# A change to a kernel

A Trainium2 kernel in Tile. Each change is traced through the code before it is run; then its result is given, and at the end why.

## The inputs

From the reference program:

~~~python
D_MODEL = 1024
BATCH = 1
SEQ = 1024
DEPTH = 1
DEC_BATCH = 8
DEC_SEQ = 8
PAST_LEN = 8192
PAGE_SIZE = 128
HEAD_DIM = 64
N_RET_HEADS = 8
RET_WIDTH = N_RET_HEADS * HEAD_DIM
N_SWA_HEADS = 8
N_SWA_KV = 2
SWA_GROUP = N_SWA_HEADS // N_SWA_KV
SWA_WIDTH = N_SWA_HEADS * HEAD_DIM
SWA_KV_WIDTH = N_SWA_KV * HEAD_DIM
MIX_WIDTH = RET_WIDTH + SWA_WIDTH
IN_WIDTH = 4 * RET_WIDTH + SWA_WIDTH + 2 * SWA_KV_WIDTH
D_FF = 4 * D_MODEL
WINDOW = 128
RET_CHUNK = 128
EPS = 1e-6
NEG_INF = -1e30
kernel_name = "hymba_retention_swa_sink_decode_step"
_drawn_inputs = setup_inputs
def setup_inputs(seed: int = 0) -> dict:
    key = jax.random.key(seed)
    ks = jax.random.split(key, 14)
    wb = min(WINDOW, PAST_LEN)
    f32 = jnp.float32
    return {
        "x_prompt": jax.random.normal(ks[0], (BATCH, SEQ, D_MODEL), f32),
        "x_sample": jax.random.normal(ks[1], (DEC_BATCH, DEC_SEQ, D_MODEL), f32),
        "state_ret": 0.5 * jax.random.normal(ks[2], (DEC_BATCH, N_RET_HEADS, HEAD_DIM, HEAD_DIM), f32),
        "cache_swa_k": jax.random.normal(ks[3], (DEC_BATCH, wb, N_SWA_KV, HEAD_DIM), f32),
        "cache_swa_v": jax.random.normal(ks[4], (DEC_BATCH, wb, N_SWA_KV, HEAD_DIM), f32),
        "norm_mix_gain": 1.0 + 0.02 * jax.random.normal(ks[5], (D_MODEL,), f32),
        "w_in": jax.random.normal(ks[6], (D_MODEL, IN_WIDTH), f32) * D_MODEL ** -0.5,
        "q_norm_gain": 1.0 + 0.02 * jax.random.normal(ks[7], (HEAD_DIM,), f32),
        "k_norm_gain": 1.0 + 0.02 * jax.random.normal(ks[8], (HEAD_DIM,), f32),
        "attn_sinks": jax.random.normal(ks[9], (N_SWA_HEADS,), f32),
        "w_out": jax.random.normal(ks[10], (MIX_WIDTH, D_MODEL), f32) * MIX_WIDTH ** -0.5,
        "norm_ffn_gain": 1.0 + 0.02 * jax.random.normal(ks[11], (D_MODEL,), f32),
        "w_up": jax.random.normal(ks[12], (D_MODEL, D_FF), f32) * D_MODEL ** -0.5,
        "w_down": jax.random.normal(ks[13], (D_FF, D_MODEL), f32) * D_FF ** -0.5,
    }
def setup_inputs(seed=0):
    import zlib
    import numpy as np
    out = dict(_drawn_inputs(seed))
    spreads = {}
    factors = {'q_norm_gain': 8.0, 'k_norm_gain': 2.961, 'norm_ffn_gain': 3.255, 'attn_sinks': 8.0}
    for name, (base, spread) in spreads.items():
        noise = np.random.default_rng([zlib.crc32(name.encode()), seed]).standard_normal(out[name].shape)
        drawn = base * np.exp(spread * noise) if base else spread * noise
        out[name] = __import__('jax').numpy.asarray(drawn.astype(out[name].dtype))
    for name, factor in factors.items():
        out[name] = (out[name] * factor).astype(out[name].dtype)
    return out
~~~

## The kernel

This version passes the check below. Parts that the changes do not touch are left out, as marked.

~~~python
from contextlib import ExitStack
import numpy as np
import concourse.bass as bass
import concourse.tile as tile
from concourse import mybir
from concourse._compat import with_exitstack
F32 = mybir.dt.float32
F32R = mybir.dt.float32r
AF = mybir.ActivationFunctionType
ALU = mybir.AluOpType
AX = mybir.AxisListType
PSUM = bass.MemoryType.PSUM
DRAM = bass.MemoryType.DRAM
TC_KW = {"schedule_with_timeline_sim": True}
P = 128
WARM = 18
T = 1088
NB = 8
Q = 272
CH = ((0, 384), (384, 384), (768, 320))
EPS = 1e-6
def tok_tile(t):
    off = 960 if t == 8 else t * 128
    c = min(off // 384, 2)
    return off, c, off - CH[c][0]
@with_exitstack
def hymba_layer(ctx: ExitStack, tc: tile.TileContext, a: dict, o: dict):
    nc = tc.nc
    const = ctx.enter_context(tc.tile_pool(name="const", bufs=1))
    front = ExitStack()
    slots = front.enter_context(tc.tile_pool(name="slots", bufs=1))
    proj = ExitStack()
    hnp = proj.enter_context(tc.tile_pool(name="hn", bufs=1, side="right", reuse_waits="tile"))
    ring = proj.enter_context(tc.tile_pool(name="ring", bufs=2, side="right", reuse_waits="tile"))
    scratch = ctx.enter_context(tc.tile_pool(name="scratch", bufs=1, space=DRAM))
    def slot(i, dt, name):
        return slots.tile([P, 3072], dt, tag=f"s{i}", name=name)
    def slot3(i, dt, name, cw):
        return slot(i, dt, name)[:, : 8 * cw].rearrange("p (k n) -> p k n", k=8)
    def hn_tile(x, c, cw):
        t_ = hnp.tile([P, 8 * cw], F32R, tag=f"hn{x}{c}", name=f"hn{x}{c}")
        return t_.rearrange("p (k n) -> p k n", k=8)
    def cload(name):
        t_ = const.tile(list(a[name].shape), F32, name="c_" + name)
        nc.sync.dma_start(t_, a[name])
        return t_
    def wload(src, kk, name, lo_eng="p", parts=2, after=()):
        hi = ring.tile([P, 2048], F32R, tag="whi", name=name + "_hi")
        lo = ring.tile([P, 2048], F32R, tag="wlo", name=name + "_lo")
        n = 2048 // parts
        after = list(after)
        for h in range(2):
            raw = ring.tile([P, 1024], F32, tag="raw", name=f"{name}_raw{h}", bufs=3)
            for q in range(0, 1024, n):
                nc.sync.dma_start(raw[:, q : q + n], src[:, h * 1024 + q : h * 1024 + q + n])
                if after:
                    load_x(*after.pop(0))
            for q in range(0, 1024, n):
                h_, l_ = (v[:, h * 1024 + q : h * 1024 + q + n] for v in (hi, lo))
                r_ = raw[:, q : q + n]
                nc.scalar.copy(h_, r_)
                eng = nc.vector if lo_eng[(2 * h + q // n) % len(lo_eng)] == "v" else nc.gpsimd
                eng.tensor_tensor(l_, r_, h_.bitcast(F32), ALU.subtract)
        return hi.rearrange("p (k n) -> p k n", k=kk), lo.rearrange("p (k n) -> p k n", k=kk)
    ones = const.tile([P, 64], F32, name="ones")
    nc.vector.memset(ones, 1.0)
    warm = const.tile([P, 1], F32, name="warm")
    nc.scalar.activation(warm, ones[:, 0:1], AF.Silu)
    g_mix = cload("g_mix")
    xs = [slot3(6 + c, F32, f"x{c}", cw) for c, (c0, cw) in enumerate(CH)]
    def load_x(c, k, n):
        c0, cw = CH[c]
        nc.sync.dma_start(
            xs[c][:, k : k + n, :],
            a["xT"][:, 8 * c0 + k * cw : 8 * c0 + (k + n) * cw].rearrange("p (k n) -> p k n", k=n),
        )
# ... lines 77 to 86 left out
    mhalf = const.tile([P, 1], F32, name="mhalf")
    nc.vector.memset(mhalf, -0.5)
    nsinks = const.tile([P, 9], F32, name="nsinks")
    nc.vector.tensor_scalar_mul(nsinks, sinks, -1.0)
    qg8 = const.tile([P, 1], F32, name="qg8")
    nc.vector.tensor_scalar_mul(qg8, qkg[:, 0:1], 0.125)
    halves2 = const.tile([P, 2], F32, name="halves2")
    nc.gpsimd.memset(halves2, 0.0)
    for h in range(2):
        nc.gpsimd.memset(halves2[h * 64 : h * 64 + 64, h : h + 1], 1.0)
    attn = ExitStack()
    nt = attn.enter_context(tc.tile_pool(name="nt", bufs=3))
    qr_d = scratch.tile([P, 4, T], F32, name="qr_d")
    kr_d = scratch.tile([P, 4, T], F32, name="kr_d")
    r_d = scratch.tile([T], F32, name="r_d")
    g_d = scratch.tile([P, 4, T], F32, name="g_d")
    ms_hi_d = scratch.tile([P, 4, T], F32, name="ms_hi_d")
    ms_lo_d = scratch.tile([P, 4, T], F32, name="ms_lo_d")
    mr_hi_d = scratch.tile([P, 4, T], F32, name="mr_hi_d")
    mr_lo_d = scratch.tile([P, 4, T], F32, name="mr_lo_d")
    y_d = scratch.tile([P, 4, 4, 2, Q], F32, name="y_d")
    u_d = [scratch.tile([P, 2, 2, 7, Q], F32, name=f"u_d{g}") for g in range(8)]
    def rsqrt_inplace(ap, n):
        nc.gpsimd.tensor_tensor(ap, ap, mhalf.broadcast_to([P, n]), ALU.pow)
    def split_scaled(src, gain, hi, lo):
        nc.scalar.activation(hi, src, AF.Copy, scale=gain)
        nc.vector.scalar_tensor_tensor(lo, src, gain, hi.bitcast(F32), ALU.mult, ALU.subtract)
    def square_sum(acc, src, k, nm, pool=False):
        cw = src.shape[-1]
        if pool:
            sq = acc if k == 0 else sp.tile([P, 384], F32, tag="qkst", name=f"sq{nm}_{k}")[:, :cw]
            nc.gpsimd.tensor_tensor(sq, src, src, ALU.mult)
            if k:
                nc.gpsimd.tensor_tensor(acc, acc, sq, ALU.add)
            return
        if k == 0:
            nc.scalar.activation(acc, src, AF.Square)
        else:
            sq = nt.tile([P, 512], F32, tag="ntmp", name=f"sq{nm}_{k}")
            nc.scalar.activation(sq[:, :cw], src, AF.Square)
            nc.vector.tensor_tensor(acc, acc, sq[:, :cw], ALU.add)
    def col_sums(out, src, rhs):
        for q in range(0, 128, 32):
            nc.tensor.matmul(out[q : q + 32], src[:, q : q + 32], rhs, start=True, stop=True)
    def inv_rms(acc, offs, rst, nm):
        n = len(offs)
        ps = psB.tile([P, 512], F32, tag="t2", name="psr" + nm)
        for i, r in enumerate(offs):
            col_sums(ps[:, i : i + 1], acc[:, r : r + 128], ones[:, 0:1])
        nc.vector.tensor_scalar(rst, ps[:, :n], 1.0 / 1024.0, EPS, ALU.mult, ALU.add)
        rsqrt_inplace(rst, n)
    def spread(c, rst, rsb):
        c0, cw = CH[c]
        n = min(cw, 1024 - c0) // 128
        nc.sync.dma_start(r_d[c0 : c0 + n * 128].rearrange("(t p) -> p t", p=128), rst[:, :n])
        if c == 2:
            nc.sync.dma_start(r_d[1024:1088].rearrange("(p t) -> p t", t=1), rst[64:128, n : n + 1])
        nc.sync.dma_start(rsb, r_d[c0 : c0 + cw].unsqueeze(0).broadcast_to([P, cw]))
    OFFS = ((0, 128, 256), (0, 128, 256), (0, 128, 192))
    def mm3(ps, lh, ll, rh, rl, first, last, more=False):
        nc.tensor.matmul(ps, lh, rh, start=first, stop=False, skip_group_check=more)
        nc.tensor.matmul(ps, ll, rh, start=False, stop=False, skip_group_check=more)
        nc.tensor.matmul(ps, lh, rl, start=False, stop=last, skip_group_check=more)
    psA = front.enter_context(tc.tile_pool(name="psA", bufs=3, space=PSUM))
    psB = front.enter_context(tc.tile_pool(name="psB", bufs=2, space=PSUM))
    wps = psB.tile([P, 512], F32, tag="t3", name="wps", bufs=1)
    for _ in range(WARM):
# ... lines 154 to 156 left out
    def bank(name):
        pool, tag, n = banks[turn[0] % 8]
        turn[0] += 1
        return pool.tile([P, 512], F32, tag=tag, bufs=n, name=name)
    hn = []
    rst = const.tile([P, 9], F32, name="rst")
    rsb = nt.tile([P, T], F32, tag="rsb", name="rsb", bufs=1)
    for c, (c0, cw) in enumerate(CH):
        hi, lo = hn_tile("h", c, cw), hn_tile("l", c, cw)
        for k in range(8):
            split_scaled(xs[c][:, k, :], g_mix[:, k : k + 1], hi[:, k, :], lo[:, k, :])
        hn.append((hi, lo))
    def proj_tok(t, w, ps):
        _, c, r = tok_tile(t)
        hi, lo = hn[c]
        for k in range(8):
            lh, ll = hi[:, k, r : r + 128], lo[:, k, r : r + 128]
            mm3(ps[:, :256], lh, ll, w[0][:, k, :], w[1][:, k, :], k == 0, k == 7)
        return ps
    sp = attn.enter_context(tc.tile_pool(name="swa", bufs=2))
    def proj_feat(w, j, c, ps):
        cw = CH[c][1]
        for k in range(8):
            lh, ll = (w[i][:, k, j * 128 : j * 128 + 128] for i in range(2))
            mm3(ps[:, :cw], lh, ll, hn[c][0][:, k, :], hn[c][1][:, k, :], k == 0, k == 7)
        return ps
    for c, (c0, cw) in list(enumerate(CH))[:2]:
        for k in range(8):
            square_sum(rsb[:, c0 : c0 + cw], xs[c][:, k, :], k, f"m{c}", c < 2)
# ... lines 186 to 190 left out
    q8 = sp.tile([P, 8, 4, 8], F32, tag="q8", name="q8", bufs=1)
    nc.vector.memset(q8s, 0.0)
    slopes = sp.tile([P, 8], F32, tag="slopes", name="slopes", bufs=1)
    for h in range(8):
        nc.gpsimd.memset(slopes[:, h : h + 1], -(2.0 ** -(h + 1)))
    dtab = sp.tile([P, 256], F32, tag="dtab", name="dtab", bufs=1)
    nslope = sp.tile([P, 1], F32, tag="nslope", name="nslope", bufs=1)
    for d_, s_ in ((dtab, "dtab"), (nslope, "nslope")):
        nc.sync.dma_start(d_, a[s_])
    k8 = sp.tile([P, 192], F32, tag="k8", name="k8", bufs=1)
    v8 = sp.tile([64, 128], F32, tag="v8", name="v8", bufs=1)
    rq = sp.tile([P, 8, 2, 4], F32, tag="rq", name="rq", bufs=1)
    nsl = sp.tile([P, 8, 2, 4], F32, tag="nsl", name="nsl", bufs=1)
    def inv_rms_q(c):
        t_ = slice(3 * c, min(3 * c + 3, 8))
        n = t_.stop - t_.start
        rt8 = rst[:, t_].unsqueeze(2).broadcast_to([P, n, 8])
        rqf, nslf = (v[:, t_].rearrange("p t h j -> p t (h j)") for v in (rq, nsl))
        nc.vector.tensor_tensor(rqf, rqf, rt8, ALU.mult)
        nc.vector.tensor_tensor(rqf, rqf, rt8, ALU.mult)
        nc.vector.tensor_scalar(rqf, rqf, 1.0 / 64.0, EPS, ALU.mult, ALU.add)
        rsqrt_inplace(rq[:, t_].rearrange("p t h j -> p (t h j)"), 8 * n)
        nc.vector.tensor_tensor(rqf, rqf, rt8, ALU.mult)
        nc.vector.reciprocal(nslf, rqf)
        nc.vector.tensor_tensor(nslf, nslf, slopes.unsqueeze(1).broadcast_to([P, n, 8]), ALU.mult)
    def proj_q(blk, w):
        for c, (c0, cw) in enumerate(CH):
            for jj in range(2):
                j = 2 * blk + jj
                ps = proj_feat(w, jj, c, bank("psq"))
                sq = nt.tile([P, 512], F32, tag="ntmp", name="sqq")
# ... lines 222 to 235 left out
                pr = psB.tile([P, 512], F32, tag="t2", name="prq")
# ... lines 237 to 249 left out
    kl = sl8[:, 2048:3072]
    for c, (c0, cw) in enumerate(CH):
        acc = rsb[:, c0 : c0 + cw]
        inv_rms(acc, OFFS[c], rst[:, 3 * c : 3 * c + 3], f"m{c}")
    for c, (c0, cw) in enumerate(CH):
        spread(c, rst[:, 3 * c : 3 * c + 3], rsb[:, c0 : c0 + cw])
    w = wload(a["w_in"][2], 8, "wkv", "v")
    for t in range(9):
        off, c, r0 = tok_tile(t)
        rt = rst[:, t : t + 1]
        ps = proj_tok(t, w, psA.tile([P, 512], F32, tag="mm", name="pst"))
        sq = sp.tile([P, 128], F32, tag="hsq", name="hsq")
        nc.scalar.activation(sq, ps[:, :128], AF.Square, scale=rt)
        r = sp.tile([P, 2], F32, tag="hr", name="hr")
        nc.vector.tensor_reduce(r, sq.rearrange("p (h d) -> p h d", h=2), AX.X, ALU.add)
        nc.vector.tensor_scalar(r, r, 1.0 / 64.0, EPS, ALU.mult, ALU.add)
        rsqrt_inplace(r, 2)
        nc.vector.tensor_scalar(r, r, rt, None, ALU.mult)
        kn = sp.tile([P, 128], F32, tag="kn", name="kn")
        nc.vector.tensor_tensor(
# ... lines 270 to 272 left out
        pt = psB.tile([P, 512], F32, tag="t2", name="ptk")[:, :128]
        nc.tensor.transpose(pt, kn, ident)
        if t < 8:
            cols = slice(t * 128, t * 128 + 128)
            for kv in range(2):
# ... lines 278 to 282 left out
                )
            nc.vector.tensor_scalar(vs[:, t, :], ps[:, 128:256], rt, None, ALU.mult)
        if t == 7:
            nc.vector.tensor_scalar(k8[:, 0:128], pt, qkg[:, 1:2], None, ALU.mult)
        if t == 8:
            nc.vector.tensor_scalar(k8[:, 128:192], pt[:, 64:128], qkg[:, 1:2], None, ALU.mult)
            nc.vector.tensor_scalar(v8, ps[64:128, 128:256], rt[64:128], None, ALU.mult)
    proj_q(1, wload(a["w_in"][1], 8, "wq1", "v"))
    for c_ in range(8):
# ... lines 292 to 295 left out
    pr = psB.tile([P, 512], F32, tag="t2", name="prq8")
# ... lines 297 to 299 left out
    rq8 = sp.tile([P, 8], F32, tag="rq8", name="rq8", bufs=1)
    nsl8 = sp.tile([P, 4], F32, tag="nsl8", name="nsl8", bufs=1)
# ... lines 302 to 314 left out
    def softmax(s, n, sk, nsk, nm, scale=None):
        mx = sp.tile([P, 4], F32, tag="mx", name="mx" + nm)
        nc.vector.tensor_reduce(mx, s, AX.X, ALU.max, negate=True)
        if scale is not None:
            nc.vector.tensor_tensor(mx, mx, scale, ALU.mult)
        nc.vector.tensor_tensor(mx, mx, nsk, ALU.min)
        es = sp.tile([P, 4], F32, tag="es", name="es" + nm)
        nc.vector.tensor_tensor(es, sk, mx, ALU.add)
        ss = sp.tile([P, 4], F32, tag="ss", name="ss" + nm)
# ... lines 324 to 330 left out
        nc.vector.reciprocal(ss, ss)
        nc.gpsimd.tensor_tensor(s, s, ss.unsqueeze(2).broadcast_to([P, 4, n]), ALU.mult)
    def transposed(s, j0, n, nm):
        pp = psB.tile([P, 512], F32, tag="t2", name="pp" + nm)
        for g in range(4):
            nc.tensor.transpose(pp[:n, g * 128 : g * 128 + 128], s[:, g, j0 : j0 + n], ident)
        return pp
    def mix_store(mh, ml, t0, n):
        for d_, m_ in ((ms_hi_d, mh), (ms_lo_d, ml)):
            nc.sync.dma_start(d_[:, :, t0 : t0 + n], m_[:, : 4 * n].bitcast(F32).rearrange("p (g n) -> p g n", g=4))
    def swa_block(c):
        pts = []
        mh = sp.tile([P, 512], F32R, tag="mh", name=f"mh{c}")
        ml = sp.tile([P, 512], F32R, tag="ml", name=f"ml{c}")
        k0 = max(c - 1, 0) * 128
        n = 128 if c == 0 else 256
        for kv in range(2):
# ... lines 348 to 350 left out
            qx = sp.tile([P, 4, 128], F32R, tag="qx", name="qx" + nm)
# ... lines 352 to 354 left out
            st = sp.tile([P, 4, 256], F32, tag="s", name="s" + nm)
            s = st[:, :, 256 - n :]
            for gg in range(2):
                ps = psB.tile([P, 512], F32, tag="t1", name="sc" + nm)
# ... lines 359 to 367 left out
            pt = sp.tile([P, 2, 512], F32, tag="pt", name="pt" + nm)
            for h in halves:
# ... lines 370 to 372 left out
                else:
                    nc.vector.tensor_copy(pt[:, h, :], pp)
            pts.append(pt)
        po = psB.tile([P, 512], F32, tag="t3", bufs=1, name=f"po{c}")
        for h in halves:
# ... lines 378 to 395 left out
    s8 = sp.tile([P, 4, 256], F32, tag="s", name="s8")[:, :, :192]
    for tt in range(2):
        ps = psB.tile([P, 512], F32, tag="t1", name="sc8")
# ... lines 399 to 417 left out
    for h, n in ((0, 128), (1, 64)):
        pp = transposed(s8, h * 128, n, "s")
        pt = nt.tile([P, 512], F32, tag="ntmp", name=f"pt8{h}")
        nc.vector.tensor_copy(pt[:n], pp[:n])
        ptv.append(pt.rearrange("p (t b k r) -> p t b k r", t=4, b=2, k=2))
    po8 = psB.tile([P, 512], F32, tag="t3", bufs=1, name="po8")
    rows = [slice(kv * 64, kv * 64 + 64) for kv in range(2)]
    for kv, p_ in enumerate(rows):
        nc.tensor.matmul(po8[p_, :256], v8[:, p_], ptv[1][0:64, :, :, kv, :], start=True, stop=False)
    for b in range(8):
        for kv, p_ in enumerate(rows):
            nc.tensor.matmul(
                po8[p_, b * 32 : b * 32 + 32], vc[:, b, p_], ptv[0][:, b // 2, b % 2, kv, :], start=False, stop=b == 7
            )
    mh = sp.tile([P, 512], F32R, tag="mh", name="mhs")
    ml = sp.tile([P, 512], F32R, tag="ml", name="mls")
# ... lines 434 to 438 left out
    for blk in range(4):
        w = wload(a["w_in"][3 + blk], 8, f"wqk{blk}")
        dst = qr_d if blk < 2 else kr_d
        for j in range(2):
            m = (blk % 2) * 2 + j
            for c, (c0, cw) in enumerate(CH):
                ps = proj_feat(w, j, c, psA.tile([P, 512], F32, tag="mm", name="psf"))
                st = sp.tile([P, 384], F32, tag="qkst", name="qkst")
                nc.vector.tensor_tensor(st[:, :cw], ps[:, :cw], rsb[:, c0 : c0 + cw], ALU.mult)
                nc.sync.dma_start(dst[:, m, c0 : c0 + cw], st[:, :cw])
    for blk in range(2):
        w = wload(a["w_in"][7 + blk], 8, f"wg{blk}")
        for j in range(2):
            for c, (c0, cw) in enumerate(CH):
                ps = proj_feat(w, j, c, psA.tile([P, 512], F32, tag="mm", name="psg"))
                st = sp.tile([P, 384], F32, tag="qkst", name="gst")[:, :cw]
                nc.vector.tensor_tensor(st, ps[:, :cw], rsb[:, c0 : c0 + cw], ALU.mult)
                nc.scalar.activation(st, st, AF.Silu)
                nc.sync.dma_start(g_d[:, 2 * blk + j, c0 : c0 + cw], st)
    attn.close()
    ret = ExitStack()
    rp = ret.enter_context(tc.tile_pool(name="ret", bufs=2, reuse_waits="tile"))
    def ret_load(t):
        off = tok_tile(t)[0]
        qt, kt = (
            rp.tile([P, 4, 128], F32, tag=n + "8" * (t == 8), name=f"{n}{t}", bufs=1 + (t < 8)) for n in ("qt", "kt")
        )
        nc.sync.dma_start(qt, qr_d[:, :, off : off + 128])
        nc.sync.dma_start(kt, kr_d[:, :, off : off + 128])
        gt = rp.tile([P, 4, 128], F32, tag="gt", name=f"gt{t}", bufs=4)
        nc.sync.dma_start(gt, g_d[:, :, off : off + 128])
        return qt, kt, gt
    loaded8 = ret_load(8)
    w_v = [wload(a["w_in"][9 + i], 8, f"wv{i}") for i in range(2)]
    decs = rp.tile([P, 48], F32, tag="decs", name="decs", bufs=1)
# ... lines 474 to 479 left out
    mixtok8 = rp.tile([P, 512], F32, tag="mixtok8", name="mixtok8", bufs=1)
    state = None
    states = [rp.tile([P, 4, 2, 64], F32, tag=f"state{i}", name=f"state{i}", bufs=1) for i in range(2)]
    for st_ in states:
        nc.gpsimd.memset(st_, 0.0)
    intra = rp.tile([P, 8, 128], F32, tag="intra", name="intra", bufs=1)
    qdec = rp.tile([P, 4, 128], F32, tag="qdec", name="qdec", bufs=1)
# ... lines 487 to 495 left out
    nc.sync.dma_start(qdecS, a["qdecS"])
    nc.gpsimd.memset(sl7b[:, 1280:2304], 0.0)
    nc.vector.tensor_tensor(ident2, ident[:, 0:64], ident[:, 64:128], ALU.add)
    vts = {}
    def value_block(t):
        vt = vts[t] = rp.tile([P, 512], F32, tag="vt", name=f"vtr{t}", bufs=5)
        for i in range(2):
            ps = proj_tok(t, w_v[i], psA.tile([P, 512], F32, tag="mm", name="pst"))
            nc.scalar.activation(vt[:, i * 256 : i * 256 + 256], ps[:, :256], AF.Copy, scale=rst[:, t : t + 1])
    def retention_block(t):
        nonlocal state
        off, _, _ = tok_tile(t)
# ... lines 508 to 511 left out
        if t == 8:
            for hh in range(2):
                ps = psB.tile([P, 512], F32, tag="t1", name="rs" + nm)
# ... lines 515 to 520 left out
                pt = rp.tile([P, 4, 128], F32, tag="rpt", name="rpt" + nm, bufs=3)
# ... lines 522 to 527 left out
        else:
            nc.scalar.copy(kh, kt)
            nc.gpsimd.tensor_tensor(kl, kt, kh.bitcast(F32), ALU.subtract)
            for hh in range(2):
                q_ = slice(hh * 64, hh * 64 + 64)
                nc.scalar.copy(qbh[q_, :, hh, :], qt[q_])
                nc.vector.tensor_tensor(qbl[q_, :, hh, :], qt[q_], qbh[q_, :, hh, :].bitcast(F32), ALU.subtract)
            for i in range(2):
                ps = psB.tile([P, 512], F32, tag="t1", name="rs" + nm)
                for p_ in (2 * i, 2 * i + 1):
                    cc = (p_ % 2) * 256
                    mm3(ps[:, cc : cc + 256], kh[:, p_, :], kl[:, p_, :], qbh[:, p_, :, :], qbl[:, p_, :, :], True, True)
                pt = rp.tile([P, 4, 128], F32, tag="rpt", name="rpt" + nm, bufs=3)
                nc.vector.tensor_tensor(
# ... lines 542 to 544 left out
        pk = psB.tile([P, 512], F32, tag="t2", name="pk" + nm)
        for p_ in range(4):
            nc.tensor.transpose(pk[:, p_ * 128 : p_ * 128 + 128], kt[:, p_, :], ident)
        kd = rp.tile([P, 512], F32, tag="kd", name="kd" + nm, bufs=1)
# ... lines 549 to 555 left out
        po = psB.tile([P, 512], F32, tag="t3", bufs=1, name="ro" + nm)
        for h in range(8):
            for q_ in (slice(64, 128),) if t == 8 else (slice(0, 64), slice(64, 128)):
                nc.tensor.matmul(
                    po[q_, h * 64 : h * 64 + 64], pts[h][rr, q_], vt[rr, h * 64 : h * 64 + 64],
                    start=h == 0, stop=h == 7 and t == 0,
                )
        if t == 8:
            for hh in range(2):
                r_ = slice(hh * 64, hh * 64 + 64)
                nc.gpsimd.tensor_tensor(
                    qdm[r_, :, :, hh, :], qt[r_, :, 64:128].rearrange("p q (b n) -> p q b n", b=4),
                    qdecS[r_].rearrange("p q (b n) -> p q b n", b=4), ALU.mult,
                )
            pc = psB.tile([P, 512], F32, tag="t2", name="pc" + nm)
# ... lines 571 to 585 left out
            for p_ in range(4):
                pu = psB.tile([P, 512], F32, tag="t2", name="pu" + nm)
                for hh in range(2):
                    h = 2 * p_ + hh
                    vx = sl8b[:, 2048 + hh * 512 : 2560 + hh * 512]
                    nc.gpsimd.tensor_tensor(
                        vx[64:128].rearrange("p (b e) -> p b e", b=8),
                        vt[64:128, h * 64 : h * 64 + 64].unsqueeze(1).broadcast_to([64, 8, 64]),
# ... lines 594 to 602 left out
        else:
            if cross:
                qd = rp.tile([P, 4, 128], F32, tag="qd", name="qd" + nm, bufs=1)
                nc.gpsimd.tensor_tensor(qd, qt, qdec, ALU.mult)
                for p_ in range(4):
                    nc.tensor.matmul(
# ... lines 609 to 611 left out
            pu = psB.tile([P, 512], F32, tag="t2", name="pu" + nm)
# ... lines 613 to 634 left out
        sq = rp.tile([P, 512], F32, tag="osq", name="osq" + nm, bufs=1)
        nc.scalar.activation(sq[rr], po[rr], AF.Square)
        r = rp.tile([P, 8], F32, tag="orr", name="orr" + nm)
        nc.vector.tensor_reduce(r[rr], sq[rr].rearrange("p (h d) -> p h d", h=8), AX.X, ALU.add)
        nc.vector.tensor_scalar(r[rr], r[rr], 1.0 / 64.0, EPS, ALU.mult, ALU.add)
        nc.gpsimd.tensor_tensor(r[rr], r[rr], mhalf[rr].broadcast_to([nr, 8]), ALU.pow)
        mt = mixtok8 if t == 8 else rp.tile([P, 512], F32, tag="mt", name="mt" + nm)
        nc.vector.tensor_tensor(
            mt[rr].rearrange("p (h d) -> p h d", h=8), po[rr].rearrange("p (h d) -> p h d", h=8),
            r[rr].unsqueeze(2).broadcast_to([nr, 8, 64]), ALU.mult,
        )
        return mt, gt
    def mix_block(t, mt, gt):
        off, c, r0 = tok_tile(t)
        d0 = 64 if t == 8 else 0
        pm = psB.tile([P, 512], F32, tag="t2", name="pm")
# ... lines 651 to 658 left out
        nc.scalar.copy(hi, g_)
        nc.gpsimd.tensor_tensor(lo, g_, hi.bitcast(F32), ALU.subtract)
        for d_, m_ in ((mr_hi_d, hi), (mr_lo_d, lo)):
            nc.sync.dma_start(d_[:, :, off + d0 : off + 128], m_.bitcast(F32))
    mixb = slot(6, F32R, "mixb").rearrange("p (t i k n) -> p t i k n", t=3, i=2, k=4)
    def pool(name, bufs=1, side=None, space=None):
        kw = {"space": space} if space else {}
        return tc.tile_pool(name=name, bufs=bufs, side=side, reuse_waits="tile", **kw)
    def halve(hi, lo, src, lo_eng):
        nc.scalar.copy(hi, src)
        lo_eng.tensor_tensor(lo, src, hi.bitcast(F32), ALU.subtract)
    def wsplit(src, tag, name, lo_eng):
        w = (mid if tag == "wb" else mw).tile([P, 2, 512], F32R, tag=tag, name=name, bufs=4)
        halve(w[:, 0, :], w[:, 1, :], src, lo_eng)
        return w
    def rawload(src, name, tag="raw", pl=None):
        raw = (pl or mw).tile([P, 1024], F32, tag=tag, name=name, bufs=3)
        nc.sync.dma_start(raw, src)
        return raw
    mix, acc, fs = {}, {}, {}
    def mix_load(s, half, pl):
        for x, d_ in zip("hl", (ms_hi_d, ms_lo_d) if half == "a" else (mr_hi_d, mr_lo_d)):
            t_ = mix[s, half + x] = pl.tile([P, 4, 2, Q], F32R, tag=f"mix{half}{x}", name=f"mix{half}{x}{s}")
            nc.sync.dma_start(
                t_.bitcast(F32).rearrange("p k h n -> p k (h n)"), d_[:, :, 2 * Q * s : 2 * Q * s + 2 * Q]
            )
    def out_proj(s, m, psum):
        raw = rawload(a["w_out"][m], f"wo{s}_{m}_raw")
        w = [wsplit(raw[:, i * 512 : i * 512 + 512], "wa", f"wo{s}_{m}_{i}", nc.vector) for i in range(2)]
        y = om.tile([P, 2, Q], F32, tag="y", name=f"y{s}_{m}", bufs=2)
        nc.sync.dma_start(y.rearrange("p h n -> p (h n)"), a["xY"][:, s, m, :])
        for h in range(2):
            ps = psum()
            for k in (4, 5, 6, 7, 0, 1, 2, 3):
                lh, ll = (w[k // 4][:, i, k % 4 * 128 : k % 4 * 128 + 128] for i in range(2))
                mh, ml = (mix[s, ("r" if k < 4 else "a") + x][:, k % 4, h, :] for x in "hl")
                mm3(ps, lh, ll, mh, ml, k == 4, k == 3)
            nc.vector.tensor_tensor(y[:, h, :], ps, y[:, h, :], ALU.add)
        kk, k2 = m % 4, m // 4
        nc.sync.dma_start(y_d[:, 2 * k2 : 2 * k2 + 2, kk, s, :], y)
        if m > 5 and s == 0:
            f = mx0.tile([P, 2, Q], F32, tag=f"f{m}", name=f"f{s}_{m}")
        else:
            f = om.tile([P, 2, Q], F32, tag=f"f{min(m, 4)}", name=f"f{s}_{m}", bufs=1 + m // 4)
        fs[s, m] = f
        nc.vector.tensor_scalar(f, y, g_ffn[:, m : m + 1], None, ALU.mult)
        if m == 0:
            acc[s] = mw.tile([P, 2, Q], F32, tag="acc", name=f"acc{s}")
# ... lines 707 to 710 left out
    def operands(s, m):
        kk, k2 = m % 4, m // 4
        f = fs[s, m]
        def put(i, src):
            halve(ops[i][s][0][:, kk, :], ops[i][s][1][:, kk, :], src, nc.vector)
        if k2 == 0:
            put(B11, f[:, 0, :])
            nc.gpsimd.tensor_tensor(f[:, 0, :], f[:, 1, :], f[:, 0, :], ALU.subtract)
            put(T1, f[:, 0, :])
        else:
            put(B21, f[:, 0, :])
            put(B22, f[:, 1, :])
            b12, t1 = fs[s, kk][:, 1, :], fs[s, kk][:, 0, :]
            nc.gpsimd.tensor_tensor(t1, f[:, 1, :], t1, ALU.subtract)
            put(T2, t1)
            nc.gpsimd.tensor_tensor(f[:, 0, :], f[:, 0, :], t1, ALU.subtract)
            put(T4, f[:, 0, :])
            nc.gpsimd.tensor_tensor(f[:, 1, :], f[:, 1, :], b12, ALU.subtract)
            put(T3, f[:, 1, :])
    def norm(s):
        ps = psM.tile([P, 512], F32, tag="b", name=f"psr{s}")
        accf = acc[s].rearrange("p h n -> p (h n)")
        for i, r in enumerate((0, 128, 256, 384, 416)):
            col_sums(ps[:, i : i + 1], accf[:, r : r + 128], ones[:, 0:1])
        rf = (rst, nsinks)[s][:, 0:5]
        nc.vector.tensor_scalar(rf, ps[:, :5], 1.0 / 1024.0, EPS, ALU.mult, ALU.add)
        rsqrt_inplace(rf, 5)
        c0 = 2 * Q * s
        nc.sync.dma_start(r_d[c0 : c0 + 512].rearrange("(t p) -> p t", p=128), rf[:, :4])
        nc.sync.dma_start(r_d[c0 + 512 : c0 + 544].rearrange("(p t) -> p t", t=1), rf[96:128, 4:5])
        nc.sync.dma_start(
            rsf[:, s, :, :].rearrange("p h n -> p (h n)"), r_d[c0 : c0 + 544].unsqueeze(0).broadcast_to([P, 544])
        )
# ... lines 744 to 753 left out
    held = {}
    for t in range(5):
        if t < 5:
            value_block(t + 3)
        held[t] = retention_block(t)
        if t:
            mix_block(t - 1, *held[t - 1])
    proj.close()
    mw = ctx.enter_context(pool("mw", side="right"))
    rsf = mw.tile([P, 2, 2, Q], F32, tag="rsf", name="rsf")
    ox = ExitStack()
    om = ox.enter_context(pool("o", side="right"))
    mxA = ox.enter_context(pool("mxA", side="right"))
    mx0x = ExitStack()
    mx0 = mx0x.enter_context(pool("mx0", side="right"))
    mix_load(0, "a", mx0)
    mix_load(1, "a", mxA)
    mix_block(4, *held[4])
    mix_load(0, "r", mx0)
    early = lambda: psA.tile([P, 512], F32, tag="mm", name="pso")[:, :Q]
# ... lines 774 to 779 left out
    for m in (6, 7):
        out_proj(0, m, early)
    ret.close()
    front.close()
    PROD = (1, 2, 6, 5, 7, 4, 3)
    B11, B21, B22, T1, T2, T3, T4 = range(7)
    RIGHT = {1: B11, 2: B21, 3: B22, 4: T4, 5: T1, 6: T2, 7: T3}
    psM = ctx.enter_context(pool("psM", 8, space=PSUM))
    def bank(name):
        return psM.tile([P, 512], F32, tag="b", name=name)[:, :Q]
    opx = ExitStack()
    ops = [[None, None] for _ in range(7)]
    def operand_tiles(s):
        opp = opx.enter_context(pool(f"ops{s}", side="left"))
        for i in PROD:
            ops[RIGHT[i]][s] = [
                opp.tile([P, 4, Q], F32R, tag=f"op{i}{x}", name=f"op{RIGHT[i]}_{s}{x}") for x in "hl"
            ]
    late = lambda: bank("pso")
    operand_tiles(0)
    for m in range(8):
        operands(0, m)
    mx0x.close()
    operand_tiles(1)
    mix_load(1, "r", ox.enter_context(pool("mxR", side="right")))
    for m in range(8):
        out_proj(1, m, late)
        operands(1, m)
        if m == 1:
            norm(0)
    ox.close()
    mid = ctx.enter_context(pool("u", side="right"))
    def left(order, src, name, lo_eng, raw_tag="raw", raw_pool=None, s_tag="S", s_pool=None, tags=("wa", "wb")):
        r1 = rawload(src[:, :1024], f"{name}_r1", raw_tag, raw_pool)
        r2 = rawload(src[:, 1024:], f"{name}_r2", raw_tag, raw_pool)
        a11, a12, a21, a22 = r1[:, :512], r1[:, 512:], r2[:, :512], r2[:, 512:]
        have = {1: a11, 2: a12, 4: a22}
        def comb(i, p_, q_, op):
            t_ = have[i] = (s_pool or mid).tile([P, 512], F32, tag=s_tag, name=f"{name}_s{i}", bufs=4)
            nc.gpsimd.tensor_tensor(t_, p_, q_, op)
        for n, i in enumerate(order):
            if i in (5, 6) and 5 not in have:
                comb(5, a21, a22, ALU.add)
                comb(6, have[5], a11, ALU.subtract)
            if i == 7:
                comb(7, a11, a21, ALU.subtract)
            if i == 3:
                comb(3, a12, have[6], ALU.subtract)
            yield wsplit(have[i], tags[n % len(tags)], f"{name}_w{i}", lo_eng)
    def up(fp):
        gen = left(PROD, a["w_up"][fp], f"wu{fp}", nc.vector)
        x, y, z = ([bank(f"ps{n}{s}") for s in range(2)] for n in "xyz")
        home = {1: (x, True), 2: (y, True), 6: (x, False), 5: (z, True), 7: (x, False), 4: (x, False), 3: (z, False)}
        rt = [mid.tile([P, 7, Q], F32, tag="rt", name=f"rt{fp}_{s}", bufs=2) for s in range(2)]
        held, wait = {}, []
        def tq(n, s):
            return mid.tile([P, Q], F32, tag="tq", name=f"{n}{fp}_{s}", bufs=10)
        def add(n, s, bank_):
            t_ = held[n, s]
            nc.vector.tensor_tensor(t_, t_, bank_, ALU.add)
            return t_
        def act(t_, src, s, h, dst):
            nc.vector.scalar_tensor_tensor(t_, src, 0.0, rsf[:, s, h, :], ALU.max, ALU.mult)
            nc.scalar.activation(dst, t_, AF.Square)
        for i in PROD:
            w = next(gen)
            for s in range(2):
                bk, first = home[i][0][s], home[i][1]
                for k in range(4):
                    lh, ll = (w[:, j, k * 128 : k * 128 + 128] for j in range(2))
                    rh, rl = (ops[RIGHT[i]][s][j][:, k, :] for j in range(2))
                    mm3(bk, lh, ll, rh, rl, first and k == 0, k == 3, not first)
                if i in (1, 6, 7):
                    t_ = held[i, s] = tq(f"m{i}", s)
                    nc.scalar.copy(t_, bk)
                if i == 2:
                    t_ = add(1, s, bk)
                    wait.append((t_, t_, s, 0, rt[s][:, B11, :]))
                    if fp or s == 0:
                        act(*wait.pop())
                    else:
                        norm(1)
                if i == 7:
                    if wait:
                        act(*wait.pop())
                    t_ = add(7, s, z[s])
                    act(t_, t_, s, 1, rt[s][:, B22, :])
                if i == 4:
                    act(tq("v", s), bk, s, 0, rt[s][:, B21, :])
                    held["v", s] = None
                if i == 3:
                    t_ = add(6, s, bk)
                    r12 = mid.tile([P, Q], F32, tag="r12", name=f"r12{fp}_{s}", bufs=2)
                    act(t_, t_, s, 1, r12)
                    r = rt[s]
                    sub = lambda o_, p_, q_: nc.gpsimd.tensor_tensor(o_, p_, q_, ALU.subtract)
                    sub(r[:, T1, :], r12, r[:, B11, :])
                    sub(r[:, T2, :], r[:, B22, :], r[:, T1, :])
                    sub(r[:, T3, :], r[:, B22, :], r12)
                    sub(r[:, T4, :], r[:, B21, :], r[:, T2, :])
                    nc.sync.dma_start(u_d[fp // 2][:, fp % 2, s, :, :], r)
    for fp in range(16):
        up(fp)
    opx.close()
    dn = ctx.enter_context(pool("dn", side="left"))
    DOWN = (1, 6, 7, 4, 5, 3, 2)
    INTO = {1: 0, 6: 1, 7: 3, 4: 2, 5: 3, 3: 1, 2: 0}
    accs, done = {}, set()
    for g in range(8):
        gens = [
            left(DOWN, a["w_down"][2 * g + 1], f"wd{g}b", nc.gpsimd, "rawb", dn, "Sb", dn, ("wb",)),
            left(DOWN, a["w_down"][2 * g], f"wd{g}a", nc.gpsimd, tags=("wa",)),
        ]
        banks = {}
        for i in DOWN:
            ws = [next(gen) for gen in gens][::-1]
            ur = dn.tile([P, 2, 2, Q], F32, tag="ur", name=f"ur{g}_{i}", bufs=2)
            nc.sync.dma_start(ur, u_d[g][:, :, :, RIGHT[i], :])
            uu = [dn.tile([P, 2, 2, Q], F32R, tag=f"u{x}", name=f"u{x}{g}_{i}", bufs=2) for x in "hl"]
            if g == 0 and i == 1:
                for f in range(2):
                    halve(uu[0][:, f], uu[1][:, f], ur[:, f], nc.vector)
            else:
                halve(uu[0], uu[1], ur, nc.vector)
            q_ = INTO[i]
            if q_ not in accs:
                accs[q_] = dn.tile([P, 4, 2, Q], F32, tag=f"a{q_}", name=f"a{q_}")
            first = i in (1, 5, 2)
            for m in range(4):
                for s in range(2):
                    if first:
                        banks[m, s] = bank("psd")
                    ps = banks[m, s]
                    for f in range(2):
                        lh, ll = (ws[f][:, j, m * 128 : m * 128 + 128] for j in range(2))
                        mm3(ps, lh, ll, uu[0][:, f, s, :], uu[1][:, f, s, :], first and f == 0, f == 1, not first)
                    to = accs[q_][:, m, s, :]
                    if (q_, m, s) not in done:
                        done.add((q_, m, s))
                        nc.scalar.copy(to, ps)
                    else:
                        nc.vector.tensor_tensor(to, to, ps, ALU.add)
                if g == 7 and i in (5, 4, 3, 2):
                    nc.sync.dma_start(o["yT"][:, q_, m], accs[q_][:, m])
        for n in range(16):
            if n * 6 // 16 + 1 == g:
                yt = dn.tile([P, 2, Q], F32, tag="yt", name=f"yt{n}", bufs=2)
                nc.sync.dma_start(yt, y_d[:, n // 4, n % 4, :, :])
                to = accs[n // 4][:, n % 4]
                nc.vector.tensor_tensor(to, to, yt, ALU.add)
def _tables():
    f = np.float32
    lg = np.log(f(1.0) - f(2.0) ** (f(-5.0) - np.arange(8, dtype=f))).astype(f)
    i = np.arange(128, dtype=f)
    diff = i[None, :] - i[:, None]
    intra = np.where(diff >= 0, np.exp(lg[:, None, None] * np.maximum(diff, 0)), 0).astype(f) * f(0.125)
    intraP = np.ascontiguousarray(intra.transpose(1, 0, 2))
    intraS = np.zeros((128, 8, 128), f)
    for b in range(8):
        q = slice(64 + 8 * b, 72 + 8 * b)
# ... lines 940 to 943 left out
    qdecS = np.tile(qdecP[:, :, 0:8], (1, 1, 8))
    decs = np.zeros((128, 48), f)
    decs[:, 0:8] = np.exp(lg[None, :] * (f(127.0) - i[:, None])).astype(f) * f(0.125)
    decs[64:, 8:16] = np.tile(np.exp(lg[None, :] * (f(7.0) - i[:8, None])).astype(f) * f(0.125), (8, 1))
# ... lines 948 to 959 left out
    for b2 in range(2):
        for kv in range(2):
            for g in range(4):
                for ii in range(8):
# ... lines 964 to 966 left out
                    for t in range(4):
                        b = 2 * t + b2
                        stab[r, t, :128] = np.where(d < 128, d, big)
                        for jj in range(ii + 1):
                            stab[r, t, 128 + 8 * b + jj] = ii - jj
    return {
        "intraP": intraP, "intraS": intraS, "qdecP": qdecP, "qdecS": qdecS, "decs": decs,
        "dtab": dtab, "stab": stab, "nslope": nslope, "ident": np.eye(128, dtype=f),
    }
_OUTS = {
# ... lines 977 to 979 left out
def _layout(inp):
# ... lines 981 to 987 left out
    def quads(w):
        k, m = w.shape
        w = w.reshape(2, k // 256, 128, 2, m // 2).transpose(2, 3, 0, 1, 4)
        return w.reshape(128, 2 * k * m // 256)
    def kblocks(w, cols):
        return np.stack([w[:, cc].reshape(8, 128, 256).transpose(1, 0, 2).reshape(128, 2048) for cc in cols])
    r = np.arange
    qs_cols = 2048 + np.concatenate([np.concatenate([r(64) + j * 64, r(64) + (j + 4) * 64]) for j in range(4)])
# ... lines 996 to 1000 left out
    ar["w_up"] = np.stack([quads(f["w_up"][:, 256 * i : 256 * i + 256]) for i in range(16)])
    ar["w_down"] = np.stack([quads(f["w_down"][256 * i : 256 * i + 256]) for i in range(16)])
    ar["g_mix"] = f["norm_mix_gain"].reshape(8, 128).T
    ar["g_ffn"] = f["norm_ffn_gain"].reshape(8, 128).T
    ar["qkg"] = np.stack([np.tile(f["q_norm_gain"], 2), np.tile(f["k_norm_gain"], 2)], axis=1)
    sk = f["attn_sinks"]
    ar["sinks"] = np.concatenate([np.tile(sk[None], (128, 1)), np.tile(np.repeat(sk, 8), 2)[:, None]], axis=1)
    ar["kc"] = f["cache_swa_k"].reshape(8, 128, 128).transpose(2, 0, 1)
    ar["vc"] = f["cache_swa_v"].reshape(8, 128, 128).transpose(1, 0, 2)
    ar["s0"] = f["state_ret"].reshape(8, 4, 2, 64, 64).transpose(2, 3, 1, 0, 4).reshape(128, 4, 8, 64)
    return {k: np.ascontiguousarray(v) for k, v in ar.items()}
def _unlayout(r):
    y = r["yT"].reshape(128, 2, 2, 4, 2, Q).transpose(4, 2, 5, 1, 3, 0).reshape(T, 1024)
    st = r["st"].reshape(2, 64, 4, 64).transpose(2, 0, 1, 3).reshape(1, 8, 64, 64)
    kp = r["kp"].T.reshape(1, 128, 2, 64)
    vp = r["vp"].reshape(1, 128, 2, 64)
    s0 = r["s0"].reshape(2, 64, 4, 8, 64).transpose(3, 2, 0, 1, 4).reshape(8, 8, 64, 64)
    kc = r["kc"].transpose(1, 2, 0).reshape(8, 128, 2, 64)
    vc = np.concatenate([r["vc"].transpose(1, 0, 2), r["vc_new"].reshape(8, 8, 128)], axis=1).reshape(8, 128, 2, 64)
    outs = (y[:1024].reshape(1, 1024, 1024), y[1024:].reshape(8, 8, 1024), st, kp, vp, s0, kc, vc)
    return tuple(np.ascontiguousarray(v) for v in outs)
def kernel(**inputs):
    import concourse.bacc as _bacc
    from concourse.bass_utils import run_bass_kernel_spmd as _run
    arrays = _layout(inputs)
    nc = _bacc.Bacc("TRN2", target_bir_lowering=False, num_devices=1)
    a = {k: nc.dram_tensor("in_" + k, v.shape, F32, kind="ExternalInput").ap() for k, v in arrays.items()}
    o = {k: nc.dram_tensor("out_" + k, s, F32, kind="ExternalOutput").ap() for k, s in _OUTS.items()}
    with tile.TileContext(nc, **TC_KW) as tc:
        hymba_layer(tc, a, o)
    r = _run(nc, [{"in_" + k: v for k, v in arrays.items()}], core_ids=[0])
    return _unlayout({k: np.asarray(r.results[0]["out_" + k]) for k in _OUTS})
~~~

## The check

Each version is built for the chip and then run in the instruction-level simulator with its race detector on. The run must end, and the outputs must be finite and agree with the reference within bounds. A version can fail by a data race, a semaphore race, a deadlock, NaN or inf, wrong values, a read of memory that it has not written, or a refusal by the build. The simulator fills memory that was never written with NaN and refuses most reads of bytes that still belong to an earlier tile. Tile gives a tile its slot at its first write; tiles of one tag take their slots in the order in which the code first writes them, while other ready work may be reordered; a deadlock over slots is found when the kernel is built.

## Change 1, to the kernel above

~~~diff
--- before.py
+++ after.py
@@ -672,7 +672,7 @@
         halve(w[:, 0, :], w[:, 1, :], src, lo_eng)
         return w
     def rawload(src, name, tag="raw", pl=None):
-        raw = (pl or mw).tile([P, 1024], F32, tag=tag, name=name, bufs=3)
+        raw = (pl or mw).tile([P, 1024], F32, tag=tag, name=name, bufs=9 if tag == "rawb" else 3)
         nc.sync.dma_start(raw, src)
         return raw
     mix, acc, fs = {}, {}, {}
@@ -808,14 +808,16 @@
         if m == 1:
             norm(0)
     ox.close()
-    mid = ctx.enter_context(pool("u", side="right"))
+    mid = ctx.enter_context(pool("w", side="right"))
+    ux = ExitStack()
+    um = ux.enter_context(pool("u", side="right"))
     def left(order, src, name, lo_eng, raw_tag="raw", raw_pool=None, s_tag="S", s_pool=None, tags=("wa", "wb")):
         r1 = rawload(src[:, :1024], f"{name}_r1", raw_tag, raw_pool)
         r2 = rawload(src[:, 1024:], f"{name}_r2", raw_tag, raw_pool)
         a11, a12, a21, a22 = r1[:, :512], r1[:, 512:], r2[:, :512], r2[:, 512:]
         have = {1: a11, 2: a12, 4: a22}
         def comb(i, p_, q_, op):
-            t_ = have[i] = (s_pool or mid).tile([P, 512], F32, tag=s_tag, name=f"{name}_s{i}", bufs=4)
+            t_ = have[i] = (s_pool or mid).tile([P, 512], F32, tag=s_tag, name=f"{name}_s{i}", bufs=10 if s_tag == "Sb" else 4)
             nc.gpsimd.tensor_tensor(t_, p_, q_, op)
         for n, i in enumerate(order):
             if i in (5, 6) and 5 not in have:
@@ -830,10 +832,10 @@
         gen = left(PROD, a["w_up"][fp], f"wu{fp}", nc.vector)
         x, y, z = ([bank(f"ps{n}{s}") for s in range(2)] for n in "xyz")
         home = {1: (x, True), 2: (y, True), 6: (x, False), 5: (z, True), 7: (x, False), 4: (x, False), 3: (z, False)}
-        rt = [mid.tile([P, 7, Q], F32, tag="rt", name=f"rt{fp}_{s}", bufs=2) for s in range(2)]
+        rt = [um.tile([P, 7, Q], F32, tag="rt", name=f"rt{fp}_{s}", bufs=2) for s in range(2)]
         held, wait = {}, []
         def tq(n, s):
-            return mid.tile([P, Q], F32, tag="tq", name=f"{n}{fp}_{s}", bufs=10)
+            return um.tile([P, Q], F32, tag="tq", name=f"{n}{fp}_{s}", bufs=10)
         def add(n, s, bank_):
             t_ = held[n, s]
             nc.vector.tensor_tensor(t_, t_, bank_, ALU.add)
@@ -869,7 +871,7 @@
                     held["v", s] = None
                 if i == 3:
                     t_ = add(6, s, bk)
-                    r12 = mid.tile([P, Q], F32, tag="r12", name=f"r12{fp}_{s}", bufs=2)
+                    r12 = um.tile([P, Q], F32, tag="r12", name=f"r12{fp}_{s}", bufs=2)
                     act(t_, t_, s, 1, r12)
                     r = rt[s]
                     sub = lambda o_, p_, q_: nc.gpsimd.tensor_tensor(o_, p_, q_, ALU.subtract)
@@ -881,26 +883,24 @@
     for fp in range(16):
         up(fp)
     opx.close()
+    ux.close()
     dn = ctx.enter_context(pool("dn", side="left"))
     DOWN = (1, 6, 7, 4, 5, 3, 2)
     INTO = {1: 0, 6: 1, 7: 3, 4: 2, 5: 3, 3: 1, 2: 0}
     accs, done = {}, set()
-    for g in range(8):
-        gens = [
-            left(DOWN, a["w_down"][2 * g + 1], f"wd{g}b", nc.gpsimd, "rawb", dn, "Sb", dn, ("wb",)),
-            left(DOWN, a["w_down"][2 * g], f"wd{g}a", nc.gpsimd, tags=("wa",)),
-        ]
+    for g, (f0, nf) in enumerate(((0, 2), (2, 4), (6, 4), (10, 4), (14, 2))):
+        gens = []
+        for f in range(nf):
+            own = ("rawb", dn, "Sb", dn) if f else ("raw", mw, "S", mid)
+            gens.append(left(DOWN, a["w_down"][f0 + f], f"wd{f0 + f}", nc.vector, *own, tags=("wb" if f % 2 else "wa",)))
         banks = {}
         for i in DOWN:
-            ws = [next(gen) for gen in gens][::-1]
-            ur = dn.tile([P, 2, 2, Q], F32, tag="ur", name=f"ur{g}_{i}", bufs=2)
-            nc.sync.dma_start(ur, u_d[g][:, :, :, RIGHT[i], :])
-            uu = [dn.tile([P, 2, 2, Q], F32R, tag=f"u{x}", name=f"u{x}{g}_{i}", bufs=2) for x in "hl"]
-            if g == 0 and i == 1:
-                for f in range(2):
-                    halve(uu[0][:, f], uu[1][:, f], ur[:, f], nc.vector)
-            else:
-                halve(uu[0], uu[1], ur, nc.vector)
+            ws = [next(gen) for gen in gens]
+            ur = dn.tile([P, 4, 2, Q], F32, tag="ur", name=f"ur{g}_{i}", bufs=2)
+            uu = [dn.tile([P, 4, 2, Q], F32R, tag=f"u{x}", name=f"u{x}{g}_{i}", bufs=2) for x in "hl"]
+            for f in range(0, nf, 2):
+                nc.sync.dma_start(ur[:, f : f + 2], u_d[(f0 + f) // 2][:, :, :, RIGHT[i], :])
+                halve(uu[0][:, f : f + 2], uu[1][:, f : f + 2], ur[:, f : f + 2], nc.vector)
             q_ = INTO[i]
             if q_ not in accs:
                 accs[q_] = dn.tile([P, 4, 2, Q], F32, tag=f"a{q_}", name=f"a{q_}")
@@ -910,19 +910,19 @@
                     if first:
                         banks[m, s] = bank("psd")
                     ps = banks[m, s]
-                    for f in range(2):
+                    for f in range(nf):
                         lh, ll = (ws[f][:, j, m * 128 : m * 128 + 128] for j in range(2))
-                        mm3(ps, lh, ll, uu[0][:, f, s, :], uu[1][:, f, s, :], first and f == 0, f == 1, not first)
+                        mm3(ps, lh, ll, uu[0][:, f, s, :], uu[1][:, f, s, :], first and f == 0, f == nf - 1, not first)
                     to = accs[q_][:, m, s, :]
                     if (q_, m, s) not in done:
                         done.add((q_, m, s))
                         nc.scalar.copy(to, ps)
                     else:
                         nc.vector.tensor_tensor(to, to, ps, ALU.add)
-                if g == 7 and i in (5, 4, 3, 2):
+                if g == 4 and i in (5, 4, 3, 2):
                     nc.sync.dma_start(o["yT"][:, q_, m], accs[q_][:, m])
-        for n in range(16):
-            if n * 6 // 16 + 1 == g:
+        if g in (1, 2):
+            for n in range(8 * g - 8, 8 * g):
                 yt = dn.tile([P, 2, Q], F32, tag="yt", name=f"yt{n}", bufs=2)
                 nc.sync.dma_start(yt, y_d[:, n // 4, n % 4, :, :])
                 to = accs[n // 4][:, n % 4]
~~~

### Trace

1. The diff, in order.
 - `rawload`: tag "rawb" gets 9 slots; "raw" keeps 3.
 - Pool "u" is split into "w" (`mid`) and a new right-side pool "u" (`um`) on its own stack `ux`.
 - `comb`: tag "Sb" gets 10 slots; "S" keeps 4.
 - `rt`, `tq` and `r12` move from `mid` to `um`.
 - `ux.close()` follows `opx.close()`, before `dn` opens.
 - The down loop has five groups, (0,2), (2,4), (6,4), (10,4), (14,2). There is one generator per weight slab, with `nc.vector` for the low half.
 - `ur` and `uu` become [P,4,2,Q], filled in pairs.
 - The matmul loop runs over `nf`, with stop at `nf - 1`.
 - The output DMA moves to g == 4, and the residual adds to g 1 and 2.

2. Names and stacks. `um` is assigned before `def up` runs, and all three uses in `up` name it. The right side holds mw, w, u in that order, so `ux.close()` removes the top one. The left side holds const and the two ops pools, which `opx.close()` removes. `left` still reaches `mid` for "wb" and `mw` for "wa" through `wsplit`. Nothing after `ux.close()` names `um`. The pool order holds.

3. Does `dn` fit? Bytes per partition:
 - mw: raw 3×4096 = 12288, wa 4×4096 = 16384, rsf 4352, acc 2176; total 35200.
 - w: S 4×2048 = 8192, wb 4×4096 = 16384; total 24576.
 - dn: rawb 9×4096 = 36864; Sb 10×2048 = 20480; ur, uh and ul 3×2×8704 = 52224; a0 to a3 4×8704 = 34816; yt 2×2176 = 4352; total 148736.
 - Sum: 208512, plus const.

 The limit is about 208 KiB by the Trainium skill's SBUF page, so about 4,300 bytes remain for const and for any mw tile in left-out lines. The up phase gives a tighter figure: ops 28×4352 = 121856, u 15232+10880+2176 = 28288, mw 35200 and w 24576 make 209920 plus the same const and mw extras. That sum is the same before and after the split, and it was allocated. The down phase asks 1408 bytes less. It fits.

4. Which old bytes does `dn` cover? It is 148736 bytes starting after const, while ops covered 121856. The last 26880 bytes therefore pass the ops region and the small gap and enter the closed "u" region, where `rt`, `tq` and `r12` lived. Could a dn tile be written while `rt` of fp = 15 is still being read by its store to `u_d[7]`? Those tiles have releases that depend on all their accessors, and Tile builds slot waits from them; `pool` passes `reuse_waits="tile"`. The pools are closed in the trace before `dn` is opened, so the new tiles wait for the releases. A similar crossing of sides already occurs when `operand_tiles(1)` on the left follows `mx0x.close()` on the right. No printed line bypasses this tracking; some dependence on the allocator remains.

5. Generators. `own` is ("raw", mw, "S", mid) for f = 0 and ("rawb", dn, "Sb", dn) otherwise. It fills `raw_tag, raw_pool, s_tag, s_pool` in position, and `tags` comes by keyword. Arguments are bound at the call, so the later reuse of `f` changes nothing. DOWN has seven entries, hence seven yields and seven `next` calls per generator.

6. Raw slots. Group 0 takes 2 rawb tiles and group 1 takes 6, which makes 8 of 9. Group 2 takes 6 more and needs old releases. `r1` is last read at i = 2 (a12) and `r2` at i = 4 (a22) or by the combinations before it. All those readers precede group 2 in code. "raw" serves only f = 0, two tiles of three slots.

7. Sb slots, a possible deadlock: a four-slab group makes 3×4 = 12 tiles in 10 slots. At i = 6 there are s5 and s6 three times, 6 tiles. At i = 7, s7 three times makes 9. At i = 3, s3 three times makes 12. The 10th finds a free slot; the 11th and 12th need two releases. The s7 tiles were last read by the splits at i = 7 and the s5 tiles by those at i = 5, all earlier in code. None of these reads waits on s3. In the next group, its six tiles at i = 6 wait only on finished users of the previous group. No cycle.

8. Weight slots. For nf = 4 each i writes wa twice (f = 0, 2) and wb twice (f = 1, 3), four slots each. The pair at i+2 waits for the matmuls of i, which need their own four `ws` and `uu`, and PSUM banks whose last reads are earlier in code. Nothing needs more than two wa and two wb tiles at once. For nf = 2 it is one each. No deadlock here either.

9. Activation tiles. `u_d[k][:, :, :, RIGHT[i], :]` is [P,2,2,Q], and `ur[:, f : f + 2]` has the same shape. First group: f = 0 reads `u_d[0]`. Group 1: f = 0 and 2 read `u_d[1]` and `u_d[2]`, slabs 2 to 5. Last group: `u_d[7]`, slabs 14 and 15. Each fp was stored by `u_d[fp // 2][:, fp % 2, ...]`, and `w_down[f0 + f]` pairs with `uu[..][:, f]`, since every f0 is even. For nf = 2 the planes 2 and 3 stay unwritten: are they read? `halve` covers f to f+2, and the matmuls run `range(nf)`, so they are not.

10. Engine legality. The low half now runs on VectorE with two SBUF inputs, both starting at partition 0, so the differing-quadrant condition does not arise. ScalarE writes `hi` before VectorE reads it, a tracked dependency.

11. PSUM. Tag "b" has 8 slots and a start i takes 8 banks. At i = 1, start is set only on f = 0's first matmul; slabs 1 to 3 add to it, and stop falls on f = 3. The stop flag has no observable hardware effect by the PSUM page. At i = 6, 7 and 4 start is False and accumulation continues on the same banks, with `more` True. The copy or add reads `ps` after each i, and the next matmul into that bank depends on that read. At i = 5 and 2 new tiles of tag "b" wait for the old ones' releases.

12. Values. Each group's bank prefix sums feed q 0, 1, 3, 2, 3, 1, 0 as before. Those prefixes are linear in the slabs, so four slabs per group sum correctly. `done` makes the first touch a copy, in g = 0 for all 32 pieces, so `accs` is defined before the residual adds. Those adds cover n = 0..7 at g = 1 and 8..15 at g = 2, each once. At g = 4, i = 4, 5, 3 and 2 are the last contributions to q 2, 3, 1 and 0, and each DMA follows its m's adds.

13. Weighing. No fault was found. The riskiest access is the first writing of dn tiles over the closed "u" pool's bytes; the releases behind `ux.close()` and `reuse_waits="tile"` close it. Next are the 12 Sb tiles in 10 slots, closed by the earlier s7 and s5 reads. `_layout`, `out_proj` and the other partly left-out functions are untouched and unjudged. The forecast is that the version passes.

Verdict before the run: it passes the check (chance of passing: 88 in 100).

### Result

The version passed the check. It also gave the right result on a Trainium2 chip.

## Why change 1 passed

A near version deadlocked:

~~~text
DeadlockException: Deadlock detected!
Tile yt2_11665 (needed by I-11666, InstDMACopy from kernel.py::927) is waiting for a slot of tag 'yt' of pool 'dn' (bufs=2); all of that tag's slots are held by yt0_11659, yt1_11662.
Tile wd3_s7_11007 (needed by I-11008, InstTensorTensor from kernel.py::821) is waiting for a slot of tag 'Sb' of pool 'dn' (bufs=4); all of that tag's slots are held by wd3_s5_10868, wd3_s6_10870, wd5_s5_10882, wd5_s6_10884.
Tile wd4_r2_10728 (needed by I-10729, InstDMACopy from kernel.py::676) is waiting for a slot of tag 'raw' of pool 'mw' (bufs=3); all of that tag's slots are held by wd2_r1_10712, wd2_r2_10714, wd4_r1_10726.
[cut]
~~~

From that version to this one:

~~~diff
--- before.py
+++ after.py
@@ -673,5 +673,5 @@
         return w
     def rawload(src, name, tag="raw", pl=None):
-        raw = (pl or mw).tile([P, 1024], F32, tag=tag, name=name, bufs=6 if tag == "rawb" else 3)
+        raw = (pl or mw).tile([P, 1024], F32, tag=tag, name=name, bufs=9 if tag == "rawb" else 3)
         nc.sync.dma_start(raw, src)
         return raw
@@ -818,5 +818,5 @@
         have = {1: a11, 2: a12, 4: a22}
         def comb(i, p_, q_, op):
-            t_ = have[i] = (s_pool or mid).tile([P, 512], F32, tag=s_tag, name=f"{name}_s{i}", bufs=4)
+            t_ = have[i] = (s_pool or mid).tile([P, 512], F32, tag=s_tag, name=f"{name}_s{i}", bufs=10 if s_tag == "Sb" else 4)
             nc.gpsimd.tensor_tensor(t_, p_, q_, op)
         for n, i in enumerate(order):
@@ -892,5 +892,5 @@
         gens = []
         for f in range(nf):
-            own = ("rawb", dn, "Sb", dn) if f % 2 else ("raw", mw, "S", mid)
+            own = ("rawb", dn, "Sb", dn) if f else ("raw", mw, "S", mid)
             gens.append(left(DOWN, a["w_down"][f0 + f], f"wd{f0 + f}", nc.vector, *own, tags=("wb" if f % 2 else "wa",)))
         banks = {}
~~~

The easiest place to break was slot supply in the four-slab groups. `ws = [next(gen) for gen in gens]` advances all four generators together, so every slab's raw and combination tiles are live at once.

In the near version slabs with f = 0 and 2 shared tag "raw", which has three slots, but two slabs load four tiles. The message shows wd2_r1, wd2_r2 and wd4_r1 holding them while wd4_r2 waits. wd2's last readers, the splits of a22 at i = 4 and a12 at i = 2, need "wa" slots, which are taken in code order, so behind slab 4's split at i = 6, and that split needs slab 4's s6, which is computed from wd4_r2.

Its "Sb" had four slots, all held by s5 and s6 of wd3 and wd5, while wd3_s7 waited. s5 is read again at i = 5 and s6 at i = 3, both after i = 7 in DOWN. The yt wait is likely a consequence: the adds depend on matmuls that never ran.

Here `if f else` leaves "raw" and "S" to one slab: two raw tiles in three slots and four S tiles in four. The other three slabs need six raw tiles of nine slots, and at most nine Sb tiles (s5, s6, s7) are live at i = 7, within ten. By i = 3 the s7 and s5 tiles have had their last reads, so the three s3 tiles get slots.

The rule comes from the code and the message: a waiting tile needs at least one slot of its tag whose last readers do not depend on it.

The trace in hindsight. Steps 6 and 7 decided it: two raw tiles in three slots, six rawb in nine, and twelve Sb tiles in ten with s7 and s5 free before s3. Recounting gives the same numbers, including 148736 bytes for `dn`, 208512 for the down phase before const, and 209920 for the up phase. Step 4's reliance on the releases of closed pools was partly assumption about the allocator. The passing check settles that the space fits and that the simulator and its race detector found no fault in the reused bytes. The separate chip run gave the right result. Step 7 could have noted that fewer than seven Sb slots would block at i = 7 at the latest: s5 and s6 of three slabs hold six, and each s7 is freed by its own split; of the smaller Sb counts, only four slots was run, and with two slabs on the tag.

To carry over. When a change makes more generators advance in lockstep, count for each tag the tiles live across all of them at each step, and check that each waiting tile's slot is freed by a reader that does not depend on it.
